# A change to a kernel

A Trainium2 kernel in raw Bass. Each change is traced through the code before it is run; then its result is given, and at the end why.

## The inputs

From the reference program:

~~~python
D_MODEL = 1024
BATCH = 1
SEQ = 512
DEPTH = 2
CHUNK = 64
N_MIXERS = 2
S5_GROUP = 16
S5_GROUPS = D_MODEL // S5_GROUP
S5_STATE = 64
S5_DT_MIN = 0.001
S5_DT_MAX = 0.1
S5_LAMBDA_RE_MAX = -1e-4
DA_HEADS = 8
DA_HEAD_DIM = D_MODEL // DA_HEADS // 2
DA_V_DIM = 2 * DA_HEAD_DIM
ROPE_THETA = 10000.0
Q_BLOCK = 128
MAX_POS_OFFSET = 65536
D_FF = 2816
CONV_WIDTH = 3
EPS = 1e-6
N_S5 = (DEPTH + 1) // 2
N_DA = DEPTH // 2
kernel_name = "hybrid_s5_diffattn_convffn_block"
~~~

The reference program's inputs, by name, type and shape:

~~~text
x: float32 [1, 512, 1024]
c: float32 [1, 1024]
positions: int32 [1, 512]
ada_w: float32 [2, 1024, 6144]
ada_b: float32 [2, 6144]
norm_g: float32 [2, 4, 1024]
s5_a_re: float32 [1, 64, 64]
s5_a_im: float32 [1, 64, 64]
s5_log_dt: float32 [1, 64]
s5_b_re: float32 [1, 64, 64, 16]
s5_b_im: float32 [1, 64, 64, 16]
s5_c_re: float32 [1, 64, 16, 64]
s5_c_im: float32 [1, 64, 16, 64]
s5_d: float32 [1, 1024]
s5_w_glu: float32 [1, 1024, 2048]
da_w_qkv: float32 [1, 1024, 3072]
da_w_o: float32 [1, 1024, 1024]
da_lq1: float32 [1, 64]
da_lk1: float32 [1, 64]
da_lq2: float32 [1, 64]
da_lk2: float32 [1, 64]
da_subln_g: float32 [1, 128]
ffn_w_in: float32 [2, 1024, 5632]
ffn_conv_w: float32 [2, 3, 5632]
ffn_conv_b: float32 [2, 5632]
ffn_w_out: float32 [2, 2816, 1024]
~~~

## The kernel

This version passes the check below. Parts that the changes do not touch are left out, as marked.

~~~python
import itertools
import math
from contextlib import ExitStack
from functools import partial
import numpy as np
import concourse.bass as bass
from concourse import mybir
F32 = mybir.dt.float32
F32R = mybir.dt.float32r
I32 = mybir.dt.int32
ALU = mybir.AluOpType
ACT = mybir.ActivationFunctionType
AXX = mybir.AxisListType.X
P = 128
D = 1024
SEQ = 512
KT = D // P
UNIT = 2048
# ... lines 19 to 21 left out
CG = 16
GROUPS = D // CG
PAIRS = GROUPS // 2
BL = 8
NB = SEQ // BL
OCTS = 4
PO = PAIRS // OCTS
LAM_MAX = -1e-4
HEADS = 8
HD = 64
# ... lines 32 to 40 left out
U_QK = U_V + N_V
# ... lines 42 to 48 stand in the diff
PI_A = 6.28125
PI_B = float(np.float32(round((TWO_PI - PI_A) * 2.0 ** 19) / 2.0 ** 19))
# ... lines 51 to 55 left out
def build(nc, a, out_t):
    ctx = ExitStack()
    with ctx:
        base = [nc.sbuf_base]
        def at(name, shape, dt, offset):
            return nc.alloc_sbuf_tensor_at(name, shape, dt, offset=offset)
# ... lines 62 to 65 left out
        def sb(name, shape, dt=F32):
            n = int(np.prod(shape[1:])) * 4
            return at(name, shape, dt, place(n))
        def sem(name):
            return ctx.enter_context(nc.semaphore(name))
        raw_at = place(2 * UNIT * 4)
# ... lines 72 to 77 left out
        h_at = place(2 * KT * SEQ * 4)
# ... lines 79 to 86 left out
        ada_ring = at("ada_ring", [P, 2, UNIT], F32, big_at + (JT - 8) * SEQ * 4)
        ada_acc = at("ada_acc", [P, 2, UNIT], F32, big_at + (2 * JT - 8) * SEQ * 4)
# ... lines 89 to 95 stand in the diff
        rot_s = at("rot_s", [P, PAIRS, NB], F32, x_at + PAIRS * NB * 4)
        lb_re = at("lb_re", [P, PAIRS, BL, CG], F32, h_at)
        lb_im = at("lb_im", [P, PAIRS, BL, CG], F32, h_at + PAIRS * BL * CG * 4)
        o = big_at
# ... lines 100 to 113 stand in the diff
        v_re = at("v_re", [P, PO * NB], F32, o); o += PO * NB * 4
        v_ni = at("v_ni", [P, PO * NB], F32, o); o += PO * NB * 4
        bc_par = at("bc_par", [P, 4, PAIRS, CG], F32, o)
# ... lines 117 to 123 stand in the diff
        blk16 = at("blk16", [P, KT, CG], F32, o); o += P * 4
# ... lines 125 to 140 left out
        ca = sb("ca", [P, 2, SEQ])
        cb = sb("cb", [P, 2, SEQ])
        sq = sb("sq", [P, 2, SEQ])
        ssum = sb("ssum", [P, SEQ])
# ... lines 145 to 147 left out
        s5s = at("s5s", [P, 32, PAIRS], F32, s5_at)
        diag = at("diag", [P, QT, P], F32, s5_at)
        on = at("on", [P, QT, P], F32, s5_at + SEQ * 4)
        ident = sb("ident", [P, P])
        ones = sb("ones", [P, P])
        modt = sb("modt", [P, 2, 48])
        ada_b = sb("ada_b", [P, 2, 48])
        norm_g = sb("norm_g", [P, 2, 4, KT])
        pre_a = sb("pre_a", [P, 4, KT])
# ... lines 157 to 163 stand in the diff
        gmask = sb("gmask", [P, BL])
        sub_g = sb("sub_g", [P, 1])
# ... lines 166 to 175 stand in the diff
                                               sem("x_in"), sem("bc_in"))
        pos_in, lam_in = sem("pos_in"), sem("lam_in")
        out_stored = sem("out_stored")
        dve_step, act_step, pool_step = sem("dve_step"), sem("act_step"), sem("pool_step")
        sel_ready = sem("sel_ready")
        ident_ready, const_ready, cond_ready = (sem("ident_ready"), sem("const_ready"),
# ... lines 182 to 202 stand in the diff
        y_tile, sqa_ready, yg_ready, sqc_ready = (sem("y_tile"), sem("sqa_ready"), sem("yg_ready"),
# ... lines 204 to 232 left out
        rot_init, rot_first, rot_copy = sem("rot_init"), sem("rot_first"), sem("rot_copy")
# ... lines 234 to 238 left out
        def wait(eng, s, n):
            if isinstance(n, int) and n <= 0:
                return
            eng.wait_ge(s, n)
# ... lines 243 to 246 left out
        def y5_bank(piece):
            return 4 if piece % 2 else 6
# ... lines 249 to 251 left out
        def wait_x(eng, r, f):
# ... lines 253 to 256 left out
            else:
# ... lines 258 to 267 stand in the diff
            if r == 2:
# ... lines 269 to 275 left out
                eng.wait_ge(y_tile, 5 * (r - 1) + 3 * (f // 4) + f % 4 + 1)
# ... lines 277 to 314 stand in the diff
            for piece in range(2, OCTS):
                load_toeplitz(piece)
            sp.wait_ge(hx_re, OCTS)
            sp.wait_ge(hx_im, OCTS)
            sp.dma_start(x[:], a["x_t"].rearrange("(t p) s -> p t s", p=P)).then_inc(x_in, 16)
            def load_unit(n, s, half):
                sp.wait_ge(split_lo, n - 1)
                sp.dma_start(raw[:, s, :], a["units"][n]).then_inc(raw_landed[s], 16)
            def load_ada(m, s):
                wait(sp, ada_added, m - 1)
                sp.dma_start(ada_ring[:, s, :], a["ada_w"][m + N_ADA_PE]).then_inc(ada_landed[s], 16)
# ... lines 326 to 364 left out
        def _(pool):
            steps = [0]
            def link(ins):
                steps[0] += 1
                ins.then_inc(pool_step, 1)
                pool.wait_ge(pool_step, steps[0])
# ... lines 371 to 373 left out
            nc.gpsimd.memset(ones[:], 1.0).then_inc(const_ready, 1)
# ... lines 375 to 389 stand in the diff
                return v.unsqueeze(2).broadcast_to([P, PAIRS, CG])
            n_rows = {}
            def complex_rows(dr, di, pr, pi, vr, vi, done):
                nc.gpsimd.tensor_tensor(dr, pr, vr, ALU.mult).then_inc(pool_step, 1)
                nc.gpsimd.tensor_tensor(ta, pi, vi, ALU.mult).then_inc(pool_step, 1)
                nc.gpsimd.tensor_tensor(di, pr, vi, ALU.mult).then_inc(pool_step, 1)
                steps[0] += 3
                link(nc.gpsimd.tensor_tensor(tb, pi, vr, ALU.mult))
                nc.gpsimd.tensor_tensor(dr, dr, ta, ALU.subtract).then_inc(done, 1)
# ... lines 399 to 407 stand in the diff
            while m < NB:
# ... lines 409 to 414 left out
                if n > 0:
# ... lines 416 to 419 left out
                    link(nc.gpsimd.tensor_tensor(t, is_, em_c, ALU.mult))
# ... lines 421 to 439 stand in the diff
                link(nc.gpsimd.tensor_copy(dst, s5s[:, 18, g].unsqueeze(2).broadcast_to([P, PO, NB])))
                nc.gpsimd.memset(dst[:, :, 0], 0.0).then_inc(decay_ready, 1)
# ... lines 442 to 445 left out
            def ffn_low(layer, lo=0, hi=JT):
                def body(j, s, half):
                    pool.wait_ge(gelu_done, j + (layer * JT + 1))
                    pool.wait_ge(conv_done, 2 * j + (2 * layer * JT + 2))
                    nc.gpsimd.tensor_tensor(ca[:, s, :], ca[:, s, :], cb[:, s, :], ALU.mult).then_inc(g_ready, 1)
# ... lines 451 to 501 left out
        def _(act):
            A = nc.scalar.activation
            for i, (dst, name) in enumerate(((cond[:, 0, :], "c_cols"), (ada_b[:], "ada_b"),
# ... lines 505 to 507 left out
                act.dma_start(dst, a[name]).then_inc(small_in, 16)
            act.wait_ge(par_in, 16)
            A(s5s[:, 3, :], s5s[:, 2, :], ACT.Tanh, scale=1.0 / 16).then_inc(tanh_ready, 1)
            act.wait_ge(small_in, 16 * 7)
            A(cond[:, 1, :], cond[:, 0, :], ACT.Silu).then_inc(cond_ready, 1)
            act.wait_ge(tanh_arg, 1)
# ... lines 514 to 549 stand in the diff
                for g in range(2 * PO * piece, 2 * PO * (piece + 1)):
# ... lines 551 to 562 stand in the diff
                    act.wait_ge(unit_done, n - 1)
                A(whi[:, s, :], raw[:, s, :], ACT.Copy).then_inc(split_hi, 1)
            def z_steps(piece):
                act.wait_ge(y5_psum, piece + 1)
                wait(act, zt_psum, piece)
# ... lines 568 to 571 left out
            def zt_steps(piece):
                for b in range(2):
                    act.wait_ge(zt_psum, piece + 1)
                    for g2 in range(2):
                        dst = hhi[:, 2 * piece + g2, :].rearrange("p (b t) -> p t b", t=BL)
                        src = psum[:, 2 + b, :].rearrange("p (t g b) -> p g t b", t=4, g=2)
                        ins = A(dst[:, 4 * b:4 * b + 4, :], src[:, g2], ACT.Copy)
# ... lines 579 to 584 stand in the diff
                    split_high(piece, piece, 0)
            def x_square(f):
                act.wait_ge(x_in, 16)
                wait(act, xsq_added, f - 2 if f > 2 else 0)
                A(x_sq[:, f % 2, :] if f else x_sum[:], x[:, f, :], ACT.Square).then_inc(xsq_ready, 1)
            def glu_squares(f):
                y, g = y_glu[:, f, :], gate[:, 0, f:f + 1]
                act.wait_ge(y_ready, f + 1)
                wait(act, sum_a, f - 2 if f > 2 else 0)
                A(sq[:, f % 2, :] if f else ssum[:], y, ACT.Square).then_inc(sqa_ready, 1)
# ... lines 595 to 791 left out
        def _(dve):
            steps = [0]
            TT, TS, STT = nc.vector.tensor_tensor, nc.vector.tensor_scalar, nc.vector.scalar_tensor_tensor
            def count(ins):
                steps[0] += 1
                return ins.then_inc(dve_step, 1)
            def here():
                dve.wait_ge(dve_step, steps[0])
            def link(ins):
                count(ins)
                here()
            def signal(s):
                here()
                dve.sem_inc(s, 1)
            def rsqrt(dst, src, scale, lk, op=ALU.mult):
                w = dst.shape[1]
                v, t = nwt[:, 0, 0:w], nwt[:, 1, 0:w]
                lk(TS(v, src, scale, EPS, op, ALU.add))
                lk(TS(t.bitcast(I32), v.bitcast(I32), 1, None, ALU.logical_shift_right))
                lk(TS(dst.bitcast(I32), t.bitcast(I32), -1.0, RSQRT_MAGIC, ALU.mult, ALU.add))
                for i in range(3):
                    lk(TT(t, dst, dst, ALU.mult))
                    lk(STT(t, t, -0.5, v, ALU.mult, ALU.mult))
                    lk(STT(dst, t, 1.5, dst, ALU.add, ALU.mult))
            def reduced(dst_sin, dst_cos, ang, t, lk):
                lk(TS(t, ang, 1.0 / TWO_PI, ROUND, ALU.mult, ALU.add))
                lk(TS(t, t, -ROUND, None, ALU.add))
                lk(STT(dst_sin, t, -PI_A, ang, ALU.mult, ALU.add))
                lk(STT(dst_sin, t, -PI_B, dst_sin, ALU.mult, ALU.add))
                lk(STT(dst_sin, t, -PI_C, dst_sin, ALU.mult, ALU.add))
                lk(TS(dst_sin, dst_sin, PI_CLAMP, -PI_CLAMP, ALU.min, ALU.max))
                lk(STT(dst_cos, dst_sin, -1.0, dst_sin, ALU.mult, ALU.max))
                lk(TS(dst_cos, dst_cos, -1.0, math.pi / 2, ALU.mult, ALU.add))
            dve.wait_ge(ident_ready, 1)
# ... lines 826 to 839 stand in the diff
                link(nc.vector.reciprocal(t1, t0))
# ... lines 841 to 846 left out
            link(TS(lam_re, a_re, LAM_MAX, None, ALU.min))
# ... lines 848 to 855 stand in the diff
            exp_from_tanh(mag, S[8])
            link(TT(S[18], mag, mag, ALU.mult))
            link(TT(S[18], S[18], S[18], ALU.mult))
            link(TT(S[18], S[18], S[18], ALU.mult))
# ... lines 860 to 869 stand in the diff
                def over(v):
                    return v.broadcast_to([P, m, PAIRS])
                qr, qi = over(pw_re[:, m:m + 1, :]), over(pw_im[:, m:m + 1, :])
                pr, pi = pw_re[:, 1:1 + m, :], pw_im[:, 1:1 + m, :]
                nr, ni = pw_re[:, m + 1:2 * m + 1, :], pw_im[:, m + 1:2 * m + 1, :]
                ta, tb = s5s[:, 20:20 + m, :], s5s[:, 24:24 + m, :]
# ... lines 876 to 894 left out
            link(TT(f_im, f_im, t0, ALU.mult))
# ... lines 896 to 927 stand in the diff
                    link(TT(modt[:, layer, c], psum[:, 7, 48 * layer + KT * ch:48 * layer + KT * ch + KT],
                            ada_b[:, layer, c], ALU.add))
                for ch in chunks:
                    sub, kind = ch // 3, ch % 3
                    c = slice(KT * ch, KT * ch + KT)
                    if kind == 1:
                        link(STT(pre_a[:, 2 * layer + sub, :], modt[:, layer, c], 1.0,
                                 norm_g[:, layer, 2 * sub, :], ALU.add, ALU.mult))
# ... lines 936 to 970 stand in the diff
            W = PO * NB
            def flat(v):
                return v.rearrange("p g b -> p (g b)")
            def split_low(n, s, half):
                dve.wait_ge(split_hi, n + 1)
                TT(wlo[:, s, :], raw[:, s, :], whi[:, s, :].bitcast(F32), ALU.subtract).then_inc(split_lo, 1)
            def zt_low(piece):
                for b in range(2):
                    dve.wait_ge(zt_hi, 2 * piece + b + 1)
                    for g2 in range(2):
                        src = psum[:, 2 + b, :].rearrange("p (t g b) -> p g t b", t=4, g=2)[:, g2]
                        dst = hlo[:, 2 * piece + g2, :].rearrange("p (b t) -> p t b", t=BL)
# ... lines 983 to 1160 left out
            def second_half_low(layer):
                c = slice(UNIT // 2, UNIT)
                dve.wait_ge(split_hi, U_FIN[layer] + 2)
                TT(wlo[:, 1, c], raw[:, 1, c], whi[:, 1, c].bitcast(F32),
                   ALU.subtract).then_inc(split_lo, 1)
            def glu(i, s):
                dve.wait_ge(sig_ready, i + 1)
                TT(y_glu[:, i, :], psum[:, 2 * s, :], ca[:, s, :], ALU.mult).then_inc(y_ready, 1)
                if i < N_GLU - 1:
                    split_low(i + 2, s, None)
                    if i < KT // 2:
                        if i:
# ... lines 1173 to 1178 stand in the diff
            first_half_low(0)
# ... lines 1180 to 1323 left out
        def _(pe):
# ... lines 1325 to 1384 stand in the diff
                wait(pe, in_read, piece)
                for i, inb in enumerate((inb_re, inb_im)):
                    for j in range(PO):
                        for g2 in range(2):
                            gp = PO * piece + j
                            ins = M(psum[64 * g2:64 * g2 + 64, i, NB * j:NB * j + NB],
                                    inb[:, gp, 64 * g2:64 * g2 + 64], u[:, 2 * gp + g2, :],
                                    start=True, stop=True)
                ins.then_inc(in_psum, 1)
# ... lines 1394 to 1396 left out
            def local(piece):
# ... lines 1398 to 1410 stand in the diff
                for i, (cl, landed) in enumerate(((cl_re, hx_re), (cl_im, hx_im))):
                    pe.wait_ge(landed, piece + 1)
                    for j in range(PO):
                        for g2 in range(2):
                            rows = slice(64 * g2, 64 * g2 + 64)
                            ins = M(out_of(piece, j, g2), hx[piece % 2][rows, i, j, 0:NB],
                                    cl[rows, PO * piece + j, 1:, :].rearrange("p k c -> p (k c)"),
                                    start=False, stop=(i == 1), skip_group_check=True)
# ... lines 1419 to 1452 stand in the diff
                w = slice(P * step, P * step + P)
# ... lines 1454 to 1474 left out
            pe.wait_ge(split_lo, 1)
# ... lines 1476 to 1481 stand in the diff
            pe.wait_ge(xsq_added, KT - 1)
# ... lines 1483 to 1744 left out
    rows = w.reshape(2, KT, P, 3, UNIT)
    first = rows[0].transpose(2, 0, 1, 3).reshape(3 * KT, P, UNIT)
    one, two, three = rows[1].transpose(2, 0, 1, 3)
    both = np.stack([two[4:], three[:4]], axis=1).reshape(KT, P, UNIT)
    return np.concatenate([first, one, two[:4], both, three[4:]])
def _cols(v):
    return v.reshape(-1, P).T
def _layout(inp):
# ... lines 1753 to 1761 left out
    return {
# ... lines 1763 to 1765 left out
        "s5_bc": np.stack([state(inp["s5_b_re"][0]), state(inp["s5_b_im"][0]),
# ... lines 1767 to 1773 stand in the diff
        "sub_g": inp["da_subln_g"][0][:, None],
        "rope_c": np.stack([np.tile(inv, P // half), sign], axis=1),
# ... lines 1776 to 1784 left out
    inp = {k: np.asarray(v) for k, v in inputs.items()}
# ... lines 1786 to 1793 left out
~~~

## The check

Each version is built for the chip and then run in the instruction-level simulator with its race detector on. The run must end, and the outputs must be finite and agree with the reference within bounds. A version can fail by a data race, a semaphore race, a deadlock, NaN or inf, wrong values, a read of memory that it has not written, or a refusal by the build. The simulator fills memory that was never written with NaN and refuses most reads of bytes that still belong to an earlier tile.

## Change 1, to the kernel above

~~~diff
--- before.py
+++ after.py
@@ -42,7 +42,7 @@
 U_WO = U_QK + N_QK
 N_UNITS = U_FOUT[1] + N_FOUT
 N_ADA_PE = 3 * KT
-N_ADA0 = 5
+ADA0_SLOT = (0, 1, 2, 3, 4, 0, 1, 2, 3, 4, 0, 1, 0, 1, 0, 5, 6, 1, 0, 5, 6, 1, 0, 5)
 THIRD = UNIT // P
 FOUT_K = 4
 TWO_PI = 2.0 * math.pi
@@ -89,7 +89,9 @@
         glu_sq = at("glu_sq", [P, 2, SEQ], F32, big_at + KT * SEQ * 4)
         x_sq = at("x_sq", [P, 2, SEQ], F32, big_at + (KT + 2) * SEQ * 4)
         x_sum = at("x_sum", [P, SEQ], F32, big_at + (KT + 4) * SEQ * 4)
-        ada0_raw = at("ada0_raw", [P, N_ADA0, UNIT], F32, raw_at)
+        ada0_raw = [at(f"ada0_raw{i}", [P, UNIT], F32,
+                       raw_at + i * UNIT * 4 if i < 5 else h_at + PAIRS * BL * CG * 4 + (i - 5) * UNIT * 4)
+                    for i in range(7)]
         inb_re = at("inb_re", [P, PAIRS, P], F32, w_at)
         inb_im = at("inb_im", [P, PAIRS, P], F32, w_at + PAIRS * P * 4)
         rot_c = at("rot_c", [P, PAIRS, NB], F32, x_at)
@@ -100,14 +102,10 @@
         u = at("u", [P, GROUPS, NB], F32, o); o += GROUPS * NB * 4
         cl_re = at("cl_re", [P, PAIRS, BL + 1, CG], F32, o); o += PAIRS * (BL + 1) * CG * 4
         cl_im = at("cl_im", [P, PAIRS, BL + 1, CG], F32, o); o += PAIRS * (BL + 1) * CG * 4
-        toep, kpad, bd = [], None, []
+        kx = at("kx", [P, BL, 2 * PO, CG], F32, h_at + 4 * SEQ * 4)
+        toep = []
         for i in range(2):
-            toep.append(at(f"toep{i}", [P, 2 * PO, BL * CG], F32, o))
-            if i == 0:
-                bd = [at("bd_re", [P, PAIRS, 2 * CG], F32, o),
-                      at("bd_im", [P, PAIRS, 2 * CG], F32, o + PAIRS * 2 * CG * 4)]
-            else:
-                kpad = at("kpad", [P, KT, (2 * BL - 1) * CG], F32, o)
+            toep.append(at(f"toep{i}", [P, BL, 2 * PO, CG], F32, o))
             o += 2 * PO * BL * CG * 4
         pw_re = at("pw_re", [P, BL + 1, PAIRS], F32, o)
         pw_im = at("pw_im", [P, BL + 1, PAIRS], F32, o + (BL + 1) * PAIRS * 4)
@@ -117,7 +115,7 @@
         hx = []
         for i in range(2):
             hx.append(at(f"hx{i}", [P, 2, PO, NB + 1], F32, o)); o += 2 * PO * (NB + 1) * 4
-        bb = at("bb", [P, 2, PAIRS, CG], F32, o)
+        kb_im = at("kb_im", [P, PAIRS, CG], F32, o)
         z = at("z", [P, BL, PO, CG], F32, o); o += BL * PO * CG * 4
         decay = at("decay", [P, PO, NB], F32, o); o += PO * NB * 4
         sel16 = at("sel16", [P, BL, CG], F32, o); o += P * 4
@@ -157,7 +155,7 @@
         gate = sb("gate", [P, 4, KT])
         convp = sb("convp", [P, 2, JT, 2, 4])
         cond = sb("cond", [P, 2, KT])
-        dskip = sb("dskip", [P, KT])
+        dskip = sb("dskip", [P, 2 * PO])
         col = sb("col", [P, 8])
         nwt = sb("nwt", [P, 4, NB])
         stat = sb("stat", [P, 48])
@@ -166,10 +164,9 @@
         rope_c = sb("rope_c", [P, 2])
         assert base[0] <= nc.sbuf_usable_end, (base[0], nc.sbuf_usable_end)
         psum = ctx.enter_context(nc.psum_tensor("psum", [P, 8, 512], F32))
-        krows = nc.dram_tensor("toeplitz_rows", [D, (2 * BL - 1) * CG], F32).ap()
         raw_landed = [sem("raw_landed0"), sem("raw_landed1")]
         split_hi, split_lo, unit_done = sem("split_hi"), sem("split_lo"), sem("unit_done")
-        ada0_landed = [sem(f"ada0_landed{i}") for i in range(N_ADA0)]
+        ada0_landed = [sem(f"ada0_landed{i}") for i in range(7)]
         ada_landed = [sem("ada_landed0"), sem("ada_landed1")]
         ada_used, ada_added, acc_clear = sem("ada_used"), sem("ada_added"), sem("acc_clear")
         par_in, small_in, u_in, x_in, bc_in = (sem("par_in"), sem("small_in"), sem("u_in"),
@@ -182,21 +179,19 @@
                                                 sem("cond_ready"))
         tanh_ready, sine_arg, sine_ready = sem("tanh_ready"), sem("sine_arg"), sem("sine_ready")
         tanh_arg = sem("tanh_arg")
-        pw_ready, bb_ready, bd_ready = sem("pw_ready"), sem("bb_ready"), sem("bd_ready")
-        lb_dve, lb_pool, cl_dve, cl_pool, row0_ready, rot_ready = (
-            sem("lb_dve"), sem("lb_pool"), sem("cl_dve"), sem("cl_pool"), sem("row0_ready"),
-            sem("rot_ready"))
+        pw_ready, bb_ready, b_copied, c_copied, kb_ready = (
+            sem("pw_ready"), sem("bb_ready"), sem("b_copied"), sem("c_copied"), sem("kb_ready"))
+        lb_dve, cl_dve, cl_pool, row0_ready, rot_ready, row_clear = (
+            sem("lb_dve"), sem("cl_dve"), sem("cl_pool"), sem("row0_ready"), sem("rot_ready"),
+            sem("row_clear"))
         row_copied, mod0_psum = sem("row_copied"), sem("mod0_psum")
         u_normed, uab_ready = sem("u_normed"), sem("uab_ready")
         inb_psum, inb_ready = sem("inb_psum"), sem("inb_ready")
-        k_psum, k_copied, k_ready, k_stored = (sem("k_psum"), sem("k_copied"), sem("k_ready"),
-                                               sem("k_stored"))
-        kzero = sem("kzero")
+        k_psum, k_copied, k_ready, toep_clear = (sem("k_psum"), sem("k_copied"), sem("k_ready"),
+                                                 sem("toep_clear"))
         toep_in = [sem("toep_in0"), sem("toep_in1")]
-        usq_ready, usq_added, usum_ready, uvar_psum = (sem("usq_ready"), sem("usq_added"),
-                                                       sem("usum_ready"), sem("uvar_psum"))
+        usq_ready, usq_summed = sem("usq_ready"), sem("usq_summed")
         mod_psum, mod_ready, mod_read = sem("mod_psum"), sem("mod_ready"), sem("mod_read")
-        row_turned = sem("row_turned")
         umod_rhs, umod_psum, u_ready = sem("umod_rhs"), sem("umod_psum"), sem("u_ready")
         in_psum, in_read, hx_re, hx_im, scanned = (sem("in_psum"), sem("in_read"), sem("hx_re"),
                                                    sem("hx_im"), sem("scanned"))
@@ -258,10 +253,8 @@
                 eng.wait_ge(x_dve, KT * r - before + f + 1 - n)
         def wait_low(eng, r, f):
             eng.wait_ge(h_low, KT * r + f + 1)
-        def ada0_slot(n):
-            return n % N_ADA0 if n < KT else n % 2
         def ada0_count(n):
-            return 16 * (n // N_ADA0 + 1 if n < KT else (n - KT) // 2 + 3)
+            return 16 * ADA0_SLOT[:n + 1].count(ADA0_SLOT[n])
         def y_bank(r, f):
             return (0, 1, 2, 3, 4, 5, 0, 1)[f] if r == 2 else (f + 4) % 8
         def wait_y(eng, r, f):
@@ -277,38 +270,36 @@
         def shift_col(r):
             layer, ffn = (r + 1) // 2, (r + 1) % 2
             return layer, 24 * ffn
-        POOL_LB, POOL_CL = (6, 7), (7, 8)
+        POOL_CL = (5, 6, 7, 8)
         block = ctx.enter_context(nc.Block())
         @block.sync
         def _(sp):
             sp.dma_start(s5s[:, 0:3, :], a["s5_par"]).then_inc(par_in, 16)
+            sp.dma_start(bc_par[:], a["s5_bc"]).then_inc(bc_in, 16)
             def load_ada0(n):
-                wait(sp, ada_used, n + 1 - N_ADA0 if n < KT else n - 2 if n < KT + 2 else n - 1)
-                slot = ada0_slot(n)
-                sp.dma_start(ada0_raw[:, slot, :], a["ada_w"][n]).then_inc(ada0_landed[slot], 16)
-            sp.wait_ge(small_in, 16 * 7)
-            load_ada0(0)
-            load_ada0(1)
-            sp.dma_start(bc_par[:], a["s5_bc"]).then_inc(bc_in, 16)
-            sp.dma_start(u[:], a["x_blocks"].rearrange("p (g b) -> p g b", g=GROUPS)).then_inc(u_in, 16)
-            for n in range(2, N_ADA_PE):
-                load_ada0(n)
-            kt = krows.rearrange("(t p) k -> p t k", p=P)
-            def store_rows(b):
-                sp.wait_ge(k_ready, b + 1)
-                sp.dma_start(kt[:, 4 * b:4 * b + 4, :], kpad[:, 4 * b:4 * b + 4, :]).then_inc(k_stored, 16)
-                sp.wait_ge(k_stored, 16 * b + 16)
+                slot = ADA0_SLOT[n]
+                older = [m for m in range(n) if ADA0_SLOT[m] == slot]
+                if older:
+                    sp.wait_ge(ada_used, older[-1] + 1)
+                elif slot >= 5:
+                    sp.wait_ge(inb_psum, 16)
+                sp.dma_start(ada0_raw[slot][:], a["ada_w"][n]).then_inc(ada0_landed[slot], 16)
             def load_toeplitz(piece):
                 wait(sp, toep_used, piece - 1)
-                for s in range(BL):
-                    src = krows[2 * PO * CG * piece:2 * PO * CG * (piece + 1), CG * s:CG * s + BL * CG]
-                    sp.dma_start(toep[piece % 2][CG * s:CG * (s + 1), :, :],
-                                 src.rearrange("(g c) k -> c g k", c=CG)).then_inc(toep_in[piece % 2], 16)
-            store_rows(0)
-            sp.wait_ge(k_psum, 2)
+                for lag in range(BL):
+                    sp.dma_start(toep[piece % 2][CG * lag:CG * (lag + 1), BL - 1 - lag:, :, :],
+                                 kx[32 * piece:32 * piece + CG, 0:lag + 1, :, :]).then_inc(toep_in[piece % 2], 16)
+            sp.wait_ge(small_in, 16 * 7)
+            sp.dma_start(u[:], a["x_blocks"].rearrange("p (g b) -> p g b", g=GROUPS)).then_inc(u_in, 16)
+            for n in range(19):
+                load_ada0(n)
+            sp.wait_ge(toep_clear, 2)
+            sp.wait_ge(k_ready, 1)
             load_toeplitz(0)
-            store_rows(1)
+            for n in range(19, 23):
+                load_ada0(n)
             load_toeplitz(1)
+            load_ada0(23)
             sp.wait_ge(ada_used, N_ADA_PE)
             for n in range(2):
                 sp.dma_start(raw[:, n, :], a["units"][n]).then_inc(raw_landed[n], 16)
@@ -375,15 +366,10 @@
             nc.gpsimd.memset(col[:, 0:1], 1.0 / D).then_inc(const_ready, 1)
             nc.gpsimd.memset(rot_c[:, :, 0], 1.0).then_inc(rot_init, 1)
             nc.gpsimd.memset(rot_s[:, :, 0], 0.0).then_inc(rot_init, 1)
-            for q in range(8):
-                pool.wait_ge(usq_ready, q + 1)
-                if q == 0:
-                    nc.gpsimd.tensor_copy(ssum[:], sq[:, 0, :]).then_inc(usq_added, 1)
-                else:
-                    pool.wait_ge(usq_added, q)
-                    nc.gpsimd.tensor_tensor(ssum[:], ssum[:], sq[:, q % 2, :], ALU.add).then_inc(usq_added, 1)
+            for i in range(2):
+                nc.gpsimd.memset(toep[i][:], 0.0).then_inc(toep_clear, 1)
             pool.wait_ge(pw_ready, 1)
-            pool.wait_ge(bb_ready, 1)
+            pool.wait_ge(bc_in, 16)
             ta = cb[:, 0, :].rearrange("p (g c) -> p g c", c=CG)
             tb = cb[:, 1, :].rearrange("p (g c) -> p g c", c=CG)
             def over_c(v):
@@ -399,9 +385,9 @@
                 nc.gpsimd.tensor_tensor(di, di, tb, ALU.add).then_inc(done, 1)
                 n_rows[done] = n_rows.get(done, 0) + 2
                 pool.wait_ge(done, n_rows[done])
-            for s in POOL_LB:
-                pr, pi = over_c(pw_re[:, s, :]), over_c(pw_im[:, s, :])
-                complex_rows(lb_re[:, :, s, :], lb_im[:, :, s, :], pr, pi, bb[:, 0], bb[:, 1], lb_pool)
+            for k in POOL_CL:
+                complex_rows(cl_re[:, :, k, :], cl_im[:, :, k, :], over_c(pw_re[:, k, :]),
+                             over_c(pw_im[:, k, :]), bc_par[:, 2], bc_par[:, 3], cl_pool)
             pool.wait_ge(rot_first, 1)
             pool.wait_ge(rot_init, 2)
             m = 1
@@ -421,19 +407,14 @@
                     link(nc.gpsimd.tensor_tensor(os, os, t, ALU.add))
                 m *= 2
             nc.gpsimd.memset(col[:, 7:8], 0.0).then_inc(rot_ready, 1)
-            for k in POOL_CL:
-                complex_rows(cl_re[:, :, k, :], cl_im[:, :, k, :], over_c(pw_re[:, k, :]),
-                             over_c(pw_im[:, k, :]), bc_par[:, 2], bc_par[:, 3], cl_pool)
             pool.wait_ge(small_in, 16 * 7)
             pool.wait_ge(sel_ready, 1)
-            tk = cb[:, 0, 0:KT * CG].rearrange("p (t c) -> p t c", c=CG)
-            link(nc.gpsimd.tensor_tensor(tk, sel16[:, 0:1, :].broadcast_to([P, KT, CG]),
-                                         dskip[:].unsqueeze(2).broadcast_to([P, KT, CG]), ALU.mult))
-            for b in range(2):
-                pool.wait_ge(k_copied, b + 1)
-                k0 = kpad[:, 4 * b:4 * b + 4, (BL - 1) * CG:BL * CG]
-                nc.gpsimd.tensor_tensor(k0, k0, tk[:, 4 * b:4 * b + 4, :], ALU.add).then_inc(k_ready, 1)
-            pool.wait_ge(k_ready, 2)
+            tk = cb[:, 0, 0:2 * PO * CG].rearrange("p (q c) -> p q c", c=CG)
+            link(nc.gpsimd.tensor_tensor(tk, sel16[:, 0:1, :].broadcast_to([P, 2 * PO, CG]),
+                                         dskip[:].unsqueeze(2).broadcast_to([P, 2 * PO, CG]), ALU.mult))
+            pool.wait_ge(k_copied, 4)
+            nc.gpsimd.tensor_tensor(kx[:, 0], kx[:, 0], tk, ALU.add).then_inc(k_ready, 1)
+            pool.wait_ge(k_ready, 1)
             for piece in range(OCTS):
                 wait(pool, scanned, piece - 1)
                 dst, g = decays[piece % 2], slice(PO * piece, PO * piece + PO)
@@ -514,36 +495,34 @@
             A(s5s[:, 8, :], s5s[:, 6, :], ACT.Tanh, scale=0.5).then_inc(tanh_ready, 1)
             act.wait_ge(sine_arg, 1)
             A(s5s[:, 13:17, :], s5s[:, 9:13, :], ACT.Sin).then_inc(sine_ready, 1)
+            act.wait_ge(bc_in, 16)
+            for i in range(2):
+                A(psum[:, 5 + i, :].rearrange("p (g c) -> p g c", c=CG), bc_par[:, i], ACT.Copy).then_inc(b_copied, 1)
             act.wait_ge(u_in, 16)
             uf = u[:, :, :].rearrange("p g b -> p (g b)")
             for q in range(8):
-                wait(act, usq_added, q - 1)
+                wait(act, usq_summed, q - 1)
                 A(sq[:, q % 2, :], uf[:, SEQ * q:SEQ * (q + 1)], ACT.Square).then_inc(usq_ready, 1)
-            act.wait_ge(bc_in, 16)
+            act.wait_ge(bb_ready, 1)
+            for i in range(2):
+                A(psum[:, 5 + i, :].rearrange("p (g c) -> p g c", c=CG), bc_par[:, 2 + i], ACT.Copy).then_inc(c_copied, 1)
+            A(kb_im[:], lb_im[:, :, 0, :], ACT.Copy, scale=-1.0).then_inc(kb_ready, 1)
             for i, cl in enumerate((cl_re, cl_im)):
                 A(cl[:, :, 0, :], bc_par[:, 2 + i], ACT.Copy).then_inc(row0_ready, 1)
-            act.wait_ge(bb_ready, 1)
-            for i, lb in enumerate((lb_re, lb_im)):
-                A(lb[:, :, 0, :], bb[:, i], ACT.Copy).then_inc(row0_ready, 1)
             def copy_row(third):
                 act.wait_ge(ada_used, KT * third + KT)
                 if third == 2:
                     act.wait_ge(mod0_psum, 1)
-                for b in range(4):
-                    ins = A(sq[32 * b:32 * b + 1, third % 2, :], psum[32 * b:32 * b + 1, third % 2, :], ACT.Copy)
-                ins.then_inc(row_copied, 1)
-            act.wait_ge(usq_added, 8)
+                A(sq[:, third % 2, :], psum[:, 2, :], ACT.Copy).then_inc(row_copied, 1)
             copy_row(0)
+            act.wait_ge(ada_used, 10)
             for t in range(16):
                 act.wait_ge(inb_psum, t + 1)
                 dst = (inb_re if t < 8 else inb_im)[:, 4 * (t % 8):4 * (t % 8) + 4, :]
-                A(dst, psum[:, 2 + t % 2, :].rearrange("p (g k) -> p g k", g=4), ACT.Copy).then_inc(inb_ready, 1)
-                if t == 8:
-                    copy_row(1)
-            copy_row(2)
+                A(dst, psum[:, 3 + t % 2, :].rearrange("p (g k) -> p g k", g=4), ACT.Copy).then_inc(inb_ready, 1)
             act.wait_ge(umod_psum, 1)
             uab = s5s[:, 22:26, :].rearrange("p a g -> p (a g)")
-            A(uab, psum[:, 6, NB:NB + 2 * GROUPS], ACT.Copy).then_inc(uab_ready, 1)
+            A(uab, psum[:, 7, P:P + 2 * GROUPS], ACT.Copy).then_inc(uab_ready, 1)
             act.wait_ge(uab_ready, 1)
             for piece in range(OCTS):
                 act.wait_ge(u_normed, piece + 1)
@@ -551,12 +530,14 @@
                     ins = A(u[:, g, :], u[:, g, :], ACT.Identity, scale=uab[:, g:g + 1],
                             bias=uab[:, GROUPS + g:GROUPS + g + 1])
                 ins.then_inc(u_ready, 1)
+                if piece == 0:
+                    act.wait_ge(k_psum, 1)
+                    for b in range(4):
+                        A(kx[:, :, 4 * b:4 * b + 4, :].rearrange("p k j c -> p j k c"),
+                          psum[:, 3 + b, :].rearrange("p (j k c) -> p j k c", j=4, k=BL),
+                          ACT.Copy).then_inc(k_copied, 1)
                 if piece == 1:
-                    act.wait_ge(kzero, 1)
-                    for b in range(2):
-                        act.wait_ge(k_psum, b + 1)
-                        A(kpad[:, 4 * b:4 * b + 4, (BL - 1) * CG:],
-                          psum[:, 4 + b, :].rearrange("p (t k) -> p t k", t=4), ACT.Copy).then_inc(k_copied, 1)
+                    copy_row(1)
             def split_high(n, s, half):
                 act.wait_ge(raw_landed[s], 16 * half + 16)
                 if not isinstance(n, int) or n >= 2:
@@ -579,6 +560,8 @@
                     ins.then_inc(zt_hi, 1)
             for piece in range(OCTS):
                 z_steps(piece)
+                if piece == 0:
+                    copy_row(2)
                 zt_steps(piece)
                 if piece < 2:
                     act.wait_ge(in_psum, 2 * piece + 2)
@@ -826,14 +809,12 @@
             link(nc.vector.tensor_reduce(sel16[:, 0, :], ident[:].rearrange("p (b c) -> p c b", c=CG), AXX, ALU.add))
             link(nc.vector.tensor_copy(sel16[:, 1:, :], sel16[:, 0:1, :].broadcast_to([P, BL - 1, CG])))
             link(nc.vector.tensor_reduce(gmask[:], ident[:].rearrange("p (b c) -> p b c", c=CG), AXX, ALU.add))
+            link(TS(blk16[:], gmask[:].unsqueeze(2).broadcast_to([P, KT, CG]), 1.0 / D, None, ALU.mult))
             signal(sel_ready)
-            count(TS(blk16[:], gmask[:].unsqueeze(2).broadcast_to([P, KT, CG]), 1.0 / D, None, ALU.mult))
-            count(nc.vector.memset(bd[0][:], 0.0))
-            count(nc.vector.memset(bd[1][:], 0.0))
-            nc.vector.memset(kpad[:, :, 0:(BL - 1) * CG], 0.0).then_inc(kzero, 1)
+            nc.vector.memset(psum[:, 2, :], 0.0).then_inc(row_clear, 1)
             S = [s5s[:, i, :] for i in range(32)]
             a_re, a_im = S[0], S[1]
-            dt, lam_re, dre, dim_ = S[4], S[5], S[6], S[7]
+            dt, lam_re, dre, dim_ = S[4], S[5], S[6], S[26]
             t0, t1, t2, t3 = S[28], S[29], S[30], S[31]
             def exp_from_tanh(dst, t):
                 link(TS(t0, t, -1.0, 1.0, ALU.mult, ALU.add))
@@ -848,8 +829,7 @@
             TT(dre, lam_re, dt, ALU.mult).then_inc(tanh_arg, 1)
             link(TT(dim_, a_im, dt, ALU.mult))
             link(TS(S[27], dim_, float(BL), None, ALU.mult))
-            reduced(S[9], S[10], dim_, t0, link)
-            reduced(S[11], S[12], S[27], t0, link)
+            reduced(s5s[:, 9:11, :], s5s[:, 11:13, :], s5s[:, 26:28, :], s5s[:, 28:30, :], link)
             signal(sine_arg)
             dve.wait_ge(tanh_ready, 2)
             mag = S[17]
@@ -860,10 +840,10 @@
             dve.wait_ge(sine_ready, 1)
             count(nc.vector.memset(pw_re[:, 0, :], 1.0))
             count(nc.vector.memset(pw_im[:, 0, :], 0.0))
-            count(TT(pw_re[:, 1, :], mag, S[14], ALU.mult))
+            count(TT(pw_re[:, 1, :], mag, S[15], ALU.mult))
             link(TT(pw_im[:, 1, :], mag, S[13], ALU.mult))
             dve.wait_ge(rot_init, 2)
-            nc.vector.tensor_copy(rot_s[:, :, 1], S[15]).then_inc(rot_copy, 1)
+            nc.vector.tensor_copy(rot_s[:, :, 1], S[14]).then_inc(rot_copy, 1)
             dve.wait_ge(rot_copy, 1)
             nc.vector.tensor_copy(rot_c[:, :, 1], S[16]).then_inc(rot_first, 1)
             for m in (1, 2, 4):
@@ -896,32 +876,28 @@
             signal(pw_ready)
             def over_c(v):
                 return v.unsqueeze(2).broadcast_to([P, PAIRS, CG])
-            ta = ca[:, 0, :].rearrange("p (g c) -> p g c", c=CG)
-            tb = ca[:, 1, :].rearrange("p (g c) -> p g c", c=CG)
-            def complex_rows(dr, di, pr, pi, vr, vi, done=None):
-                count(TT(dr, pr, vr, ALU.mult))
+            def bank(b):
+                return psum[:, b, :].rearrange("p (g c) -> p g c", c=CG)
+            ta, tb = bank(0), bank(1)
+            def complex_rows(dr, di, pr, pi, vr, vi, xr=None, xi=None):
+                xr, xi = (dr, di) if xr is None else (xr, xi)
+                count(TT(xr, pr, vr, ALU.mult))
                 count(TT(ta, pi, vi, ALU.mult))
-                count(TT(di, pr, vi, ALU.mult))
+                count(TT(xi, pr, vi, ALU.mult))
                 link(TT(tb, pi, vr, ALU.mult))
-                count(TT(dr, dr, ta, ALU.subtract))
-                link(TT(di, di, tb, ALU.add))
-            dve.wait_ge(bc_in, 16)
-            complex_rows(bb[:, 0], bb[:, 1], over_c(f_re), over_c(f_im), bc_par[:, 0], bc_par[:, 1])
-            for g2 in range(2):
-                rows = slice(64 * g2, 64 * g2 + 64)
-                cols = slice(CG * g2, CG * g2 + CG)
-                nc.vector.tensor_copy(bd[0][rows, :, cols], bb[rows, 0]).then_inc(bd_ready, 1)
-                TS(bd[1][rows, :, cols], bb[rows, 1], -1.0, None, ALU.mult).then_inc(bd_ready, 1)
-            dve.wait_ge(bd_ready, 4)
+                count(TT(dr, xr, ta, ALU.subtract))
+                link(TT(di, xi, tb, ALU.add))
+            def lb_rows(steps_):
+                for m in steps_:
+                    complex_rows(lb_re[:, :, m, :], lb_im[:, :, m, :], over_c(pw_re[:, m, :]),
+                                 over_c(pw_im[:, m, :]), bank(3), bank(4))
+            dve.wait_ge(b_copied, 2)
+            xr, xi = (ca[:, i, :].rearrange("p (g c) -> p g c", c=CG) for i in range(2))
+            complex_rows(bank(3), bank(4), over_c(f_re), over_c(f_im), bank(5), bank(6), xr, xi)
+            count(nc.vector.tensor_copy(lb_re[:, :, 0, :], bank(3)))
+            link(nc.vector.tensor_copy(lb_im[:, :, 0, :], bank(4)))
             signal(bb_ready)
-            dve.wait_ge(usq_added, 8)
-            us = nwt[:, 2, :]
-            nc.vector.tensor_reduce(us, ssum[:].rearrange("p (g b) -> p b g", g=8), AXX, ALU.add).then_inc(usum_ready, 1)
-            for s in range(1, BL):
-                if s not in POOL_LB:
-                    complex_rows(lb_re[:, :, s, :], lb_im[:, :, s, :], over_c(pw_re[:, s, :]),
-                                 over_c(pw_im[:, s, :]), bb[:, 0], bb[:, 1])
-            signal(lb_dve)
+            lb_rows(range(1, 5))
             def modulation(layer, chunks):
                 for ch in chunks:
                     c = slice(KT * ch, KT * ch + KT)
@@ -936,35 +912,33 @@
                     if kind == 2:
                         link(TT(gate[:, 2 * layer + sub, :], modt[:, layer, c],
                                 norm_g[:, layer, 2 * sub + 1, :], ALU.mult))
-            dve.wait_ge(uvar_psum, 1)
-            urs = nwt[:, 3, :]
-            rsqrt(urs, psum[:, 6, 0:NB], 1.0, link)
+            dve.wait_ge(usq_summed, 8)
+            us, urs, urs_p = nwt[:, 2, :], nwt[:, 3, :], psum[:, 7, 256:256 + NB]
+            link(nc.vector.tensor_reduce(us, psum[:, 7, :].rearrange("p (g b) -> p b g", g=8), AXX, ALU.add))
+            rsqrt(urs, us, 1.0, link)
+            link(nc.vector.tensor_copy(urs_p, urs))
             G = 2 * PO
             for piece in range(OCTS):
                 g = slice(G * piece, G * piece + G)
-                TT(u[:, g, :], u[:, g, :], urs.unsqueeze(1).broadcast_to([P, G, NB]),
+                TT(u[:, g, :], u[:, g, :], urs_p.unsqueeze(1).broadcast_to([P, G, NB]),
                    ALU.mult).then_inc(u_normed, 1)
-            def output_powers(ks):
-                for k in ks:
-                    if k not in POOL_CL:
-                        complex_rows(cl_re[:, :, k, :], cl_im[:, :, k, :], over_c(pw_re[:, k, :]),
-                                     over_c(pw_im[:, k, :]), bc_par[:, 2], bc_par[:, 3])
+            lb_rows(range(5, BL))
+            signal(lb_dve)
             dve.wait_ge(mod0_psum, 1)
             modulation(0, (0, 1))
             um = ca[:, 0, 0:2 * GROUPS].rearrange("p (a t g) -> p a t g", a=2, t=KT)
             for i, v in enumerate((pre_a[:, 0, :], modt[:, 0, 0:KT])):
                 TT(um[:, i], v.unsqueeze(2).broadcast_to([P, KT, BL]),
                    gmask[:].unsqueeze(1).broadcast_to([P, KT, BL]), ALU.mult).then_inc(umod_rhs, 1)
-            dve.wait_ge(umod_psum, 1)
-            output_powers(range(1, BL // 2))
-            signal(cl_dve)
-            output_powers(range(BL // 2, BL + 1))
+            dve.wait_ge(c_copied, 2)
+            for k in range(1, BL + 1):
+                if k not in POOL_CL:
+                    complex_rows(cl_re[:, :, k, :], cl_im[:, :, k, :], over_c(pw_re[:, k, :]),
+                                 over_c(pw_im[:, k, :]), bank(5), bank(6))
             signal(cl_dve)
             dve.wait_ge(cl_pool, 2 * len(POOL_CL))
-            dve.wait_ge(row0_ready, 4)
-            dve.wait_ge(mod_psum, 2)
-            modulation(0, (2, 3, 4, 5))
-            signal(mod_read)
+            dve.wait_ge(row0_ready, 2)
+            dve.wait_ge(umod_psum, 1)
             for i in range(2):
                 count(nc.vector.memset(hx[i][:, :, :, 0], 0.0))
             dve.wait_ge(rot_ready, 1)
@@ -1173,6 +1147,10 @@
                             x_square_add(2 * i)
                         x_square_add(2 * i + 1)
                     ada_step(i, s, i // 2 + 1, i, 0)
+                if i == 0:
+                    dve.wait_ge(mod_psum, 2)
+                    modulation(0, (2, 3, 4, 5))
+                    signal(mod_read)
                 tile_sums(0, i)
             for i in range(N_GLU - 1):
                 glu(i, i % 2)
@@ -1325,60 +1303,52 @@
             M = nc.tensor.matmul
             def ada_unit(n):
                 third, k = divmod(n, KT)
-                pe.wait_ge(ada0_landed[ada0_slot(n)], ada0_count(n))
+                pe.wait_ge(ada0_landed[ADA0_SLOT[n]], ada0_count(n))
                 if k == 0:
-                    wait(pe, row_copied, third - 1)
+                    wait(pe, row_copied, third)
                 for b in range(4):
-                    ins = M(psum[32 * b:32 * b + 1, third % 2, :], cond[:, 1, k:k + 1],
-                            ada0_raw[:, ada0_slot(n), 512 * b:512 * b + 512],
+                    ins = M(psum[32 * b:32 * b + 1, 2, :], cond[:, 1, k:k + 1],
+                            ada0_raw[ADA0_SLOT[n]][:, 512 * b:512 * b + 512],
                             start=(k == 0), stop=(k == KT - 1))
                 ins.then_inc(ada_used, 1)
             def turn_row(third):
                 pe.wait_ge(row_copied, third + 1)
-                if third:
-                    pe.wait_ge(mod_psum if third > 1 else mod0_psum, 1)
-                for b in range(4):
-                    rows = slice(32 * b, 32 * b + 1)
-                    for q in range(4):
-                        f = THIRD * third + 4 * b + q
-                        ins = M(psum[:, 7, f:f + 1], sq[rows, third % 2, P * q:P * q + P], ones[rows, 0:1],
-                                start=True, stop=True)
-                    if b < 3:
-                        ins.then_inc(row_turned, 1)
-                        pe.wait_ge(row_turned, 3 * third + b + 1)
+                for q in range(4):
+                    out = psum[:, 7, THIRD * third:THIRD * third + THIRD].rearrange("p (b q) -> p q b", q=4)
+                    ins = M(out[:, q], sq[:, third % 2, P * q:P * q + P], ident[:, 0:P:32], start=True, stop=True)
                 ins.then_inc(mod_psum if third else mod0_psum, 1)
             def reduce_acc(slot, col0):
                 for f in range(THIRD):
                     ins = M(psum[:, 7, col0 + f:col0 + f + 1], ada_acc[:, slot, P * f:P * f + P],
                             ones[:, 0:1], start=True, stop=True)
                 ins.then_inc(mod_psum, 1)
+            pe.wait_ge(sel_ready, 1)
+            for q in range(8):
+                pe.wait_ge(usq_ready, q + 1)
+                M(psum[:, 7, :], blk16[:].rearrange("p g c -> p (g c)"), sq[:, q % 2, :], start=(q == 0),
+                  stop=(q == 7)).then_inc(usq_summed, 1)
             pe.wait_ge(cond_ready, 1)
+            pe.wait_ge(row_clear, 1)
             for n in range(KT):
                 ada_unit(n)
-                if n == 5:
-                    pe.wait_ge(usum_ready, 1)
-                    M(psum[:, 6, 0:NB], blk16[:].rearrange("p g c -> p (g c)"), nwt[:, 2, :],
-                      start=True, stop=True).then_inc(uvar_psum, 1)
+            pe.wait_ge(u_normed, OCTS)
             turn_row(0)
-            for n in range(KT, 2 * KT):
+            for n in range(KT, 12):
                 ada_unit(n)
-            pe.wait_ge(lb_pool, 2 * len(POOL_LB))
             pe.wait_ge(lb_dve, 1)
-            pe.wait_ge(row0_ready, 4)
+            pe.wait_ge(kb_ready, 1)
             for t in range(16):
                 wait(pe, inb_ready, t - 1)
                 lb = lb_re if t < 8 else lb_im
                 for q in range(4):
-                    ins = nc.tensor.transpose(psum[:, 2 + t % 2, P * q:P * q + P],
+                    ins = nc.tensor.transpose(psum[:, 3 + t % 2, P * q:P * q + P],
                                               lb[:, 4 * (t % 8) + q].rearrange("p t c -> p (t c)"), ident[:])
                 ins.then_inc(inb_psum, 1)
-                if t % 2:
-                    ada_unit(2 * KT + t // 2)
             pe.wait_ge(umod_rhs, 2)
-            M(psum[:, 6, NB:NB + 2 * GROUPS], sel16[:].rearrange("p t c -> p (t c)"),
+            M(psum[:, 7, P:P + 2 * GROUPS], sel16[:].rearrange("p t c -> p (t c)"),
               ca[:, 0, 0:2 * GROUPS], start=True, stop=True).then_inc(umod_psum, 1)
-            turn_row(1)
-            turn_row(2)
+            for n in range(12, 15):
+                ada_unit(n)
             pe.wait_ge(inb_ready, 16)
             def inputs(piece):
                 pe.wait_ge(u_ready, piece + 1)
@@ -1398,13 +1368,11 @@
                 pe.wait_ge(toep_in[piece % 2], 16 * BL * (piece // 2 + 1))
                 wait(pe, z_ready, 2 * (piece - 1))
                 if piece == 0:
-                    pe.wait_ge(mod_read, 1)
-                if y5_bank(piece) == 4:
-                    pe.wait_ge(k_copied, 2)
+                    pe.wait_ge(k_copied, 4)
                 for j in range(PO):
                     for g2 in range(2):
                         ins = M(out_of(piece, j, g2), u[:, 2 * (PO * piece + j) + g2, :],
-                                toep[piece % 2][:, 2 * j + g2, :], start=(j % 4 == 0), stop=False,
+                                toep[piece % 2][:, :, PO * g2 + j, :], start=(j % 4 == 0), stop=False,
                                 skip_group_check=True)
                 ins.then_inc(toep_used, 1)
             def carried(piece):
@@ -1419,34 +1387,42 @@
                 ins.then_inc(y5_psum, 1)
             def back(piece):
                 pe.wait_ge(z_ready, 2 * piece + 2)
+                pe.wait_ge(row_copied, 3)
                 wait(pe, zt_lo, 2 * piece)
                 for t in range(BL):
                     ins = nc.tensor.transpose(psum[:, 2 + t // 4, P * (t % 4):P * (t % 4) + P],
                                               z[:, t].rearrange("p g c -> p (g c)"), ident[:])
                 ins.then_inc(zt_psum, 1)
+            pe.wait_ge(cl_dve, 1)
             inputs(0)
-            for kh in range(2):
-                pe.wait_ge(cl_dve, kh + 1)
-                if kh:
-                    pe.wait_ge(cl_pool, 2)
-                ks = slice(kh * BL // 2, (kh + 1) * BL // 2)
-                for t in range(KT):
-                    for q in range(4):
-                        gp = 4 * t + q
-                        c0 = P * (t % 4) + kh * P // 2
-                        out = psum[32 * q:32 * q + 32, 4 + t // 4, c0:c0 + P // 2]
-                        for i, cl in enumerate((cl_re, cl_im)):
-                            ins = M(out, bd[i][:, gp, :], cl[:, gp, ks, :].rearrange("p k c -> p (k c)"),
+            pe.wait_ge(cl_pool, 2 * len(POOL_CL))
+            pe.wait_ge(row0_ready, 2)
+            for j in range(PO):
+                for i in range(2):
+                    for piece in range(OCTS):
+                        gp = PO * piece + j
+                        for g2 in range(2):
+                            rows = slice(64 * g2, 64 * g2 + 64)
+                            ins = M(psum[32 * piece:32 * piece + CG, 3 + 2 * g2 + j // 4,
+                                         P * (j % 4):P * (j % 4) + P],
+                                    kb_im[rows, gp, :] if i else lb_re[rows, gp, 0, :],
+                                    (cl_im if i else cl_re)[rows, gp, 0:BL, :].rearrange("p k c -> p (k c)"),
                                     start=(i == 0), stop=(i == 1), skip_group_check=True)
-                    if kh and t % 4 == 3:
-                        ins.then_inc(k_psum, 1)
-            pe.wait_ge(cl_pool, 2 * len(POOL_CL))
-            for piece in range(OCTS):
+            ins.then_inc(k_psum, 1)
+            for n in (15, 16):
+                ada_unit(n)
+            inputs(1)
+            for n in (17, 18):
+                ada_unit(n)
+            local(0)
+            carried(0)
+            for n in range(19, N_ADA_PE):
+                ada_unit(n)
+            for piece in range(1, OCTS):
                 if piece + 1 < OCTS:
                     inputs(piece + 1)
                 local(piece)
-                if piece:
-                    back(piece - 1)
+                back(piece - 1)
                 carried(piece)
             def gemm_step(s, step, hi, lo, bank=None, w_hi=None, w_lo=None):
                 half, k = divmod(step, KT)
@@ -1476,6 +1452,8 @@
             first_unit((0, 1))
             back(OCTS - 1)
             first_unit(range(2, KT)).then_inc(unit_done, 1)
+            turn_row(1)
+            turn_row(2)
             glu(1, 1, 0)
             pairs(pe, 2, N_GLU - 2, glu)
             glu(N_GLU - 2, 0, None)
@@ -1767,7 +1745,8 @@
                            state(inp["s5_c_re"][0].transpose(0, 2, 1)),
                            state(inp["s5_c_im"][0].transpose(0, 2, 1))], axis=1),
         "c_cols": _cols(inp["c"][0]),
-        "d_cols": _cols(inp["s5_d"][0]),
+        "d_cols": np.pad(inp["s5_d"][0].reshape(OCTS, PO, 2, CG).transpose(0, 3, 2, 1).reshape(OCTS, CG, 2 * PO),
+                         ((0, 0), (0, CG), (0, 0))).reshape(P, 2 * PO),
         "ada_b": np.stack([_cols(v) for v in inp["ada_b"]], axis=1),
         "norm_g": np.stack([np.stack([_cols(v) for v in g], axis=1) for g in inp["norm_g"]], axis=1),
         "conv_par": conv.reshape(2, 4, 2, JT, P).transpose(4, 0, 3, 2, 1),
~~~

### Trace

1. Hunks in order.
- `ADA0_SLOT`: 24 entries over 7 slots. Slots 5 and 6 lie at h_at+16384 and h_at+24576.
- `kx` at h_at+8192 (8192 B). `toep` is now [P, BL, 2*PO, CG]. `bd`, `kpad`, `krows` and `bb` go; `kb_im` takes bb's place.
- `dskip` is now [P,16]. Semaphores are renamed or added.
- SP: bc_par moved up to second, ahead of the u and ada0 loads, new ada0 and Toeplitz order.
- Pool: toep clears, rows 5..8 of cl, D term on `kx`.
- ACT: B and C copied to banks 5 and 6, squares, whole-bank `copy_row`, `kx` copies.
- DVE: bank 2 clear, double-width `reduced`, PSUM temporaries in banks 0, 1, 3, 4, `urs_p` in bank 7, `modulation(0, (2, 3, 4, 5))` moved into GLU trip 0.
- PE: square sums in bank 7, rows in bank 2, K in banks 3..6, `turn_row(1)` and `(2)` after the first unit.
- Host: `d_cols`.

2. Do the ada slots collide? Slots 2..4 are last used by n=7,8,9. ACT's inb copies follow `act.wait_ge(ada_used, 10)`. Unit 15 is the first in slot 5 and waits `inb_psum, 16`. Slot 5 overlays lb_im, whose other reader is the kb_im copy, and PE waits `kb_ready` before the transposes. Count for n=23: slot 5 appears at 15, 19, 23, giving 48. Closed.

3. Can SP and PE lock? SP issues n=0..18. n=18 needs ada_used 15, and PE runs 12..14 before `inputs(0)`. Toeplitz 0 needs k_ready: K matmuls, ACT copies, Pool add; none needs a later SP load. n=22 needs ada_used 19, and PE runs 17 and 18 before `local(0)`. n=23 needs 20, and unit 19 follows `carried(0)`. Toeplitz 1 waits for nothing new. `copy_row(1)` needs ada_used 16, and its u_ready 2 is already given. Unit 16 waits row_copied 2 after unit 15. `copy_row(2)` needs 24, which PE reaches before `back(0)`, itself waiting row_copied 3. No cycle.

4. Row bank 2: M=1 writes fill partitions 0, 32, 64, 96, while ACT reads all 128. DVE's memset covers them and PE waits `row_clear`. In `turn_row`, ident columns 0, 32, 64, 96 select rows 32b, landing at column 16*third+4b+q, the old f. sq slot 0 is rewritten by `copy_row(2)` only after mod0_psum. sq slot 1 next belongs to `glu_squares(1)`, needing y_ready 2, behind GLU 1 on PE, issued after both turns. Closed by PE order, since the Trainium skill's TensorE page says MATMULs complete in program order.

5. Bank 7: accumulation over q=0..7 uses start only at q=0. DVE reduces after usq_summed 8 and writes columns 256:320; PE waits `u_normed, OCTS` before `turn_row(0)`. umod takes 128:256. DVE reads chunks 0 and 1 before umod_rhs, and ACT reads after umod_psum. `local(0)` in banks 6 and 7 waits k_copied 4, after that ACT read. Closed.

6. DVE temporaries: is there ever a pair of PSUM inputs? For B, `xr` is in ca and `ta` in bank 0: one. For lb, `vr` is bank 3 and `pr` SBUF, then lb_re minus bank 0: one. For cl the same with banks 5 and 6. `u*urs_p`: one. ACT overwrites banks 5 and 6 only after bb_ready. Transposes into banks 3 and 4 follow lb_dve. `inputs(0)` into banks 0 and 1 follows cl_dve. Legal and ordered.

7. Sine order: S9:11 hold the two sine arguments and S11:13 the cosine arguments, so S13, S14, S15, S16 are sin θ, sin 8θ, cos θ, cos 8θ. The edited uses S15, S13, S14, S16 match. Slots 26 and 27 are reused by tb after the sine work.

8. K values: g2 picks banks 3,4 or 5,6, so row tiles 0 and 64 never share a bank. For one j, i=0 starts each quadrant and i=1 adds before another start in that quadrant. The bank's q is 4b+j%4 = 8*g2+j, equal to `PO * g2 + j` and to the d_cols order. Partitions 16..31 of each quadrant hold older finite data: transposes in banks 3 and 4, C copies in 5 and 6. Closed.

9. Toeplitz: for lag 0 destination 7:8 and source 0:1; for lag 3 destination 4:8 and source 0:4; for lag 7 destination 0:8 and source 0:8. k = t-7+s, the old kpad offset. Zeros come from Pool, with SP waiting toep_clear 2. Eight DMAs make 128 = 16*BL, the full total. `kx` overlays lb_re, read last by K before k_psum. hhi is taken as starting at h_at (its line is left out): tiles 4.. would then be written at piece 2, after `local(3)` has waited for the last loads.

10. Overlays and row counts: kb_im shares z's bytes, and z is written after y5_psum, behind the K matmuls. bc_par under hx: DVE waits cl_pool 8 and row0_ready 2, and its own C reads came through banks 5 and 6, with c_copied waited. Pool makes four rows of two increments: 8. Closed.

11. The moved modulation writes `gate[:, 0]` from chunk 2. Who reads it first? ACT's `glu_squares(f)` binds `g = gate[:, 0, f:f + 1]` and waits `y_ready, f + 1`. Formerly chunk 2 was computed before any DVE GLU work, so y_ready 1 also covered gate. Now trip 0 of DVE runs: sig_ready 1, `TT(y_glu...)` with y_ready 1, `split_low(2, s, None)`, `x_square_add(1)`, `ada_step`, wait `mod_psum, 2`, modulation, `signal(mod_read)`, `tile_sums(0, 0)`. So y_ready 1 is given before gate is written.

12. Does another wait cover f=0? The printed waits of `glu_squares(0)` are y_ready 1 and `wait(act, sum_a, 0)`, which returns at once. PE's two turns precede GLU 1 but wait for no DVE modulation. ACT's row copies are earlier and order nothing after the gate write. mod_read loses its only printed waiter in `local`. For f=1, y_ready 2 follows the modulation on DVE, so only tile 0 is exposed. The line consuming `g`, and ACT's call position, are left out; a wait there would save it.

13. The other moved result, pre_a and gate for the FFN half, is consumed after the GLU trips. mod_psum 2 arises from both late turns, each giving one increment, with neither dependent on DVE trip 0's end. No deadlock.

14. Weighing: layout, arithmetic, PSUM bank use and slot order close. The one open exposure is tile 0's gate: ACT's read is ordered by a semaphore that now fires before DVE's write. On the printed waits this would be reported as a data race. Confidence is moderate because the consuming line is not visible. Forecast: a data race on gate at the first GLU tile.

Verdict before the run: it fails with a data race (chance of passing: 48 in 100).

### Result

The version passed the check. It also gave the right result on a Trainium2 chip.

## Why change 1 passed

A near version failed with a data race:

~~~text
PsumBankConflict: PSUM bank conflict (core 0): Activation READ(psum) and the earlier DVE READ(psum) both use PSUM bank 3, partitions 0-31, and nothing orders them: the earlier instruction is DVE instruction #78 and engine Activation is only synchronized with DVE instructions through #74.
Prior Instruction I-2435 : DVE TensorTensor out=[dt.float32@psum_set+512:[[4096, 128], [1, 512]]] in=[dt.float32@pw_im_85_set+32:[[288, 128], [1, 32], [0, 16]], dt.float32@psum_set+1536:[[4096, 128], [1, 512]]] op=AluOpType.mult  update:S[dve_step]++1
[cut]
~~~

From that version to this one:

~~~diff
--- before.py
+++ after.py
@@ -507,7 +507,5 @@
             for i in range(2):
                 A(psum[:, 5 + i, :].rearrange("p (g c) -> p g c", c=CG), bc_par[:, 2 + i], ACT.Copy).then_inc(c_copied, 1)
-            for i, lb in enumerate((lb_re, lb_im)):
-                A(lb[:, :, 0, :], psum[:, 3 + i, :].rearrange("p (g c) -> p g c", c=CG), ACT.Copy).then_inc(row0_ready, 1)
-            A(kb_im[:], psum[:, 4, :].rearrange("p (g c) -> p g c", c=CG), ACT.Copy, scale=-1.0).then_inc(kb_ready, 1)
+            A(kb_im[:], lb_im[:, :, 0, :], ACT.Copy, scale=-1.0).then_inc(kb_ready, 1)
             for i, cl in enumerate((cl_re, cl_im)):
                 A(cl[:, :, 0, :], bc_par[:, 2 + i], ACT.Copy).then_inc(row0_ready, 1)
@@ -897,4 +895,6 @@
             xr, xi = (ca[:, i, :].rearrange("p (g c) -> p g c", c=CG) for i in range(2))
             complex_rows(bank(3), bank(4), over_c(f_re), over_c(f_im), bank(5), bank(6), xr, xi)
+            count(nc.vector.tensor_copy(lb_re[:, :, 0, :], bank(3)))
+            link(nc.vector.tensor_copy(lb_im[:, :, 0, :], bank(4)))
             signal(bb_ready)
             lb_rows(range(1, 5))
@@ -938,5 +938,5 @@
             signal(cl_dve)
             dve.wait_ge(cl_pool, 2 * len(POOL_CL))
-            dve.wait_ge(row0_ready, 4)
+            dve.wait_ge(row0_ready, 2)
             dve.wait_ge(umod_psum, 1)
             for i in range(2):
@@ -1337,5 +1337,4 @@
                 ada_unit(n)
             pe.wait_ge(lb_dve, 1)
-            pe.wait_ge(row0_ready, 4)
             pe.wait_ge(kb_ready, 1)
             for t in range(16):
@@ -1398,4 +1397,5 @@
             inputs(0)
             pe.wait_ge(cl_pool, 2 * len(POOL_CL))
+            pe.wait_ge(row0_ready, 2)
             for j in range(PO):
                 for i in range(2):
~~~

The tightest place is the window after `signal(bb_ready)`. DVE goes straight into `lb_rows(range(1, 5))`, reading banks 3 and 4, while ACT is released by the same semaphore. In the near version ACT then copied lb row 0 and `kb_im` out of `psum[:, 3 + i, :]` and `psum[:, 4, :]`. The message names an ACT read against DVE #78 in bank 3, partitions 0-31. #78 writes bank 1 from `pw_im` row 1 and bank 3, so it is `link(TT(tb, pi, vr, ALU.mult))` for m=1; ACT was synchronized only through #74, which fits the end of the B product before bb_ready.

The rule, from the message and the Trainium skill's PSUM page, is that two engines may not use one bank and quadrant at once, reads included.

Here DVE makes both row copies, the second under `link`, before `signal(bb_ready)`. ACT then reads `lb_im[:, :, 0, :]` in SBUF, and DVE writes only rows 1 and up. ACT's C copies use banks 5 and 6, whose B readers finished before bb_ready, while DVE uses 0, 1, 3 and 4. No wait between ACT and DVE was added; ACT's reads of banks 3 and 4 were removed. The counts on `row0_ready` drop from 4 to 2 to match, and PE's wait for it moves from before the transposes to before the K matmuls.

The trace in hindsight. Steps 11 and 12 went wrong. They took ACT's read of gate, through the `g` that `y, g = y_glu[:, f, :], gate[:, 0, f:f + 1]` binds, as guarded by y_ready alone. That line only builds slices. The printed instruction after the waits is `A(sq[:, f % 2, :] if f else ssum[:], y, ACT.Square)`, which does not read gate. The waits shown also stand ahead of the gate read in the left-out lines, but for tile 0 they do not prove gate written; the left-out `act.wait_ge(mod_read, 1)`, which ACT passes before `glu_squares(0)`, does, and step 14 turned its absence from the print into a forecast. The passing version has no such race, as its run shows.

Step 6 reached the right region but stopped at "ACT overwrites banks 5 and 6 only after bb_ready". It did not ask which banks ACT reads after bb_ready while DVE reads 3 and 4. The two `tensor_copy` lines and `A(kb_im[:], lb_im[:, :, 0, :]` answer that. The slot counts in steps 2 and 3 recount correctly.

To carry over. When values move into PSUM as temporaries, list for each handover semaphore the banks each engine reads or writes afterwards, reads against reads included. Place a read at the instruction whose operands name the buffer, not at a Python slice bound above it, and count every wait ahead of it on its engine, those in left-out lines too.
